# A change to a kernel

A Trainium2 kernel in raw Bass. Each change is traced through the code before it is run; then its result is given, and at the end why.

## The inputs

From the reference program:

~~~python
D_MODEL = 1024
BATCH = 1
SEQ = 2048
DEPTH = 1
DEC_BATCH = 1
DEC_SEQ = 32
PAST_LEN = 128
CHUNK = 64
QBLK = 128
MIX_WIDTH = D_MODEL
MLA_HEADS = 8
MLA_NOPE = 64
MLA_ROPE = 32
MLA_V = 64
Q_LORA = 384
KV_LORA = 256
ROPE_BASE = 10000.0
MLA_OUT = MLA_HEADS * MLA_V
MLA_IN = Q_LORA + KV_LORA + MLA_ROPE
MLA_SCALE = (MLA_NOPE + MLA_ROPE) ** -0.5
RWKV_HEADS = 8
RWKV_N = 64
RWKV_DIM = RWKV_HEADS * RWKV_N
DECAY_LORA = 64
AAA_LORA = 64
GATE_LORA = 128
RWKV_IN = 3 * RWKV_DIM + DECAY_LORA + AAA_LORA + GATE_LORA
IN_WIDTH = MLA_IN + RWKV_IN
N_GROUPS = 4
EXPERTS_PER_GROUP = 8
N_EXPERTS = N_GROUPS * EXPERTS_PER_GROUP
TOP_K = 2
D_EXPERT = 256
MOE_BLK = 256
LN_EPS = 1e-5
RMS_EPS = 1e-6
GN_EPS = 64e-5
NEG_INF = -1e30
DN_ALPHA = (2 * DEPTH) ** 0.25
DN_BETA = (8 * DEPTH) ** -0.25
kernel_name = "hybrid_mla_rwkv7_hmoe_stream_step"
F32 = jnp.float32
~~~

The reference program's inputs, by name, type and shape:

~~~text
x_prompt: float32 [1, 2048, 1024]
x_sample: float32 [1, 32, 1024]
cache_ckv: float32 [1, 1, 128, 256]
cache_kpe: float32 [1, 1, 128, 32]
state_wkv: float32 [1, 1, 8, 64, 64]
state_shift: float32 [1, 1, 1792]
w_in: float32 [1, 1024, 2464]
q_norm_g: float32 [1, 384]
kv_norm_g: float32 [1, 256]
w_uq: float32 [1, 384, 8, 96]
w_ukv: float32 [1, 256, 8, 128]
mu_shift: float32 [1, 1792]
w0: float32 [1, 512]
w2: float32 [1, 64, 512]
a0: float32 [1, 512]
a2: float32 [1, 64, 512]
g2: float32 [1, 128, 512]
k_k: float32 [1, 512]
k_a: float32 [1, 512]
r_k: float32 [1, 8, 64]
lnx_g: float32 [1, 512]
lnx_b: float32 [1, 512]
w_o: float32 [1, 1024, 1024]
ln1_g: float32 [1, 1024]
ln1_b: float32 [1, 1024]
w_gr: float32 [1, 1024, 4]
b_gr: float32 [1, 4]
w_er: float32 [1, 1024, 32]
b_er: float32 [1, 32]
w_eg: float32 [1, 32, 1024, 256]
w_eu: float32 [1, 32, 1024, 256]
w_ed: float32 [1, 32, 256, 1024]
ln2_g: float32 [1, 1024]
ln2_b: float32 [1, 1024]
~~~

## The kernel

This version passes the check below. Parts that the changes do not touch are left out, as marked.

~~~python
from contextlib import ExitStack
import numpy as np
import concourse.bass as bass
from concourse import mybir
F32 = mybir.dt.float32
I32 = mybir.dt.int32
ALU = mybir.AluOpType
ACT = mybir.ActivationFunctionType
AX = mybir.AxisListType
P = 128
D = 1024
SEQ, DEC, PAST = 2048, 32, 128
NT = SEQ // P + 1
TOK = NT * P
H = 8
NOPE, ROPE, VD = 64, 32, 64
QK = NOPE + ROPE
QL, KVL = 384, 256
CQ, CKV = QL // P, KVL // P
# ... lines 20 to 26 left out
NBLK = (ASSIGN + NE * (P - 1)) // P
# ... lines 28 to 117 left out
class Steps:
    def __init__(self, nc, ctx, name, names=None):
        self.sem = ctx.enter_context(nc.semaphore(name))
        self.name, self.names, self.seen = name, STEPS.get(name, ()) if names is None else names, 0
        self.per = len(self.names)
    def mark(self, ins, name):
        assert self.names[self.seen] == name, (self.name, self.seen, name)
        self.seen += 1
        ins.then_inc(self.sem, 1)
# ... lines 127 to 129 left out
    def done(self, turn, name):
        return self.per * (turn + 1) + self.names.index(name) + 1
class Dmas:
    def __init__(self, nc, ctx, name, n, start=0):
        self.sem = ctx.enter_context(nc.semaphore(name))
        self.n, self.start = n, start
    def go(self, ins):
        ins.then_inc(self.sem, 16)
    def done(self, turn):
        return 16 * self.n * (turn + 1 + self.start)
class Turn:
# ... lines 141 to 149 left out
    def _wait(self, counts, name, turn):
        v = self.known.get((counts.sem.name, name, turn))
# ... lines 152 to 154 left out
    def do(self, ins, name):
        self.own.mark(ins, name)
        self.eng.wait_ge(self.own.sem, self.own.done(self.i, name))
    def mark(self, ins, name):
        self.own.mark(ins, name)
    def w(self, steps, name):
        self._wait(steps, name, 0)
    def w0(self, steps, name):
        self._wait(steps, name, -1)
    def next_done(self, steps, name):
        self._wait(steps, name, 1)
# ... lines 166 to 204 left out
def layered(eng, count, stages, order):
    for _, _, steps, _ in stages:
        if steps is not None:
            eng.sem_inc(steps.sem, steps.per)
# ... lines 209 to 211 left out
        for letter, lag, steps, body in stages:
# ... lines 213 to 235 left out
def mixer(nc, io, scr):
    with ExitStack() as ctx:
        def sb(name, shape, dt=F32):
            return ctx.enter_context(nc.sbuf_tensor("mx_" + name, shape, dt))
        bank = [ctx.enter_context(nc.psum_tensor(f"mx_bank{b}", [P, 512], F32)) for b in range(8)]
# ... lines 241 to 247 left out
        ident = sb("ident", [P, P])
# ... lines 249 to 298 left out
        S = sb("S", [P, 4, VD])
# ... lines 300 to 313 left out
        ten, vec, act, pol = B["tensor"], B["vector"], B["scalar"], B["gpsimd"]
        oten, ovec, oact = (Steps(nc, ctx, "heads_" + n) for n in ("tensor", "vector", "scalar"))
        consts = Dmas(nc, ctx, "mx_consts", 13)
        w_part = [ctx.enter_context(nc.semaphore(f"mx_w_part{k}")) for k in range(5)]
        setup = ctx.enter_context(nc.semaphore("mx_setup"))
        passed = ctx.enter_context(nc.semaphore("mx_passed"))
        first_x, first_xT = (ctx.enter_context(nc.semaphore("mx_first_" + n)) for n in ("x", "xT"))
        biases = ctx.enter_context(nc.semaphore("mx_biases"))
# ... lines 322 to 339 left out
        def _(sp):
# ... lines 341 to 394 left out
            def rwkv(t):
                t.ahead((vec, "state_in", -1), (vec, "state", 0))
                i = t.i if isinstance(t.i, int) else sp.snap(t.i)
# ... lines 398 to 405 left out
            def heads_out(t):
                t.ahead((ovec, "gated", 0))
                col = bass.ds(t.i * P if isinstance(t.i, int) else sp.snap(t.i * P), P)
                yield
                t.w(ovec, "gated")
                rwkv_out.go(sp.dma_start(scr["rwT"].rearrange("(c p) n -> p c n", p=P)[:, :, col], ys[:]))
            layered(sp, NT, (("a", 0, None, project), ("b", 1, None, rwkv), ("c", 2, None, heads_out)), "abcabcaba")
            for d in (mla_out, rwkv_out, edge_out, state_out):
                sp.wait_ge(d.sem, d.done(NT - 1))
            sp.wait_ge(x_in.sem, x_in.done(NT + 1))
        @block.gpsimd
        def _(g):
# ... lines 418 to 420 left out
            g.wait_ge(consts.sem, consts.done(0))
# ... lines 422 to 442 left out
        def _(a):
            a.wait_ge(consts.sem, consts.done(0))
            a.activation(negh[:], par[:, 20:28], ACT.Copy, scale=0.5).then_inc(biases, 1)
            a.activation(mu1[:], mu, ACT.Copy, scale=-1.0, bias=1.0).then_inc(biases, 1)
            a.activation(own2[:, 0, :], lev0, ACT.Copy).then_inc(biases, 1)
            a.activation(own2[:, 1, :], incl, ACT.Copy).then_inc(biases, 1)
            a.activation(kah[:, 0, :], kac, ACT.Copy, scale=0.5).then_inc(biases, 1)
            a.activation(kah[:, 1, :], kac, ACT.Copy, scale=-0.5, bias=1.0).then_inc(biases, 1)
            a.wait_ge(biases, 6)
            a.wait_ge(setup, 5)
            for k in range(2):
                a.wait_ge(first_x, k + 1)
                a.activation(xT[:, 4 * k:4 * k + 4, :], b4[k], ACT.Copy).then_inc(first_xT, 1)
            def project(t):
# ... lines 457 to 467 left out
                for k, b, c0, c1 in GROUPS:
                    t.w(aten, f"pr_proj{k}")
                    t.mark(a.activation(pr[:, c0:c1, 1:P + 1], b4[b][:, 0:c1 - c0, :], ACT.Copy), f"pr{k}")
# ... lines 471 to 473 left out
                a.activation(edge[:, 0, :], pr[:, :, DEC], ACT.Copy)
                t.mark(a.activation(edge[:, 1, :], pr[:, :, P], ACT.Copy), "edges")
# ... lines 476 to 478 left out
                t.mark(a.activation(qn[:], b4[2], ACT.Copy), "q_nope")
                yield
                for k in range(2):
                    t.w(aten, f"x_transposed{k}")
                    t.mark(a.activation(xT[:, 4 * k:4 * k + 4, :], b4[k], ACT.Copy), f"xT{k}")
                    yield
                t.w(aten, "ckv_tokens")
                t.mark(a.activation(ckt[:], bank[2][:, 0:KVL + ROPE], ACT.Copy), "ckv_tokens")
            def rwkv(t):
# ... lines 488 to 490 left out
                def own(name, c0, c1):
                    for c in range(c0, c1):
                        ins = a.activation(u[:, c, :], pr[:, c, 1:P + 1], ACT.Copy, scale=mu1[:, c:c + 1])
# ... lines 494 to 535 left out
                t.mark(a.activation(gg[:], b4[6], ACT.Copy), "g_out")
                yield
                t.w(ten, "v_tokens")
                t.mark(a.activation(vt[:], b8[4], ACT.Copy), "v_tokens")
                yield
                t.w(ten, "b_tokens")
                t.mark(a.activation(bt[:], b8[7], ACT.Copy), "b_tokens")
                yield
                t.w(ten, "k_tokens")
                t.mark(a.activation(kt[:], b8[4], ACT.Copy), "k_tokens")
                yield
                for c in range(2):
                    t.w(ten, f"G{c}")
                    t.mark(a.activation(Gs[:, 4 * c:4 * c + 4, :], b8[4][:, 0:4, :], ACT.Copy), f"G{c}")
                    yield
                    t.w(ten, f"SA{c}")
                    t.mark(a.activation(SA[:, 4 * c:4 * c + 4, :], b8[5][:, 0:4, :], ACT.Copy), f"SA{c}")
# ... lines 553 to 556 left out
                t.mark(a.activation(ys[:], b4[7], ACT.Copy), "y")
                yield
                t.mark(a.activation(gk[:], gg[:], ACT.Copy), "g_kept")
# ... lines 560 to 572 left out
        def _(pe):
            pe.wait_ge(consts.sem, consts.done(0))
# ... lines 575 to 581 left out
            def transposed(k):
                for c in range(4):
                    ins = pe.transpose(b4[k][:, c, :], x[:, (4 * k + c) * P:(4 * k + c + 1) * P], ident[:, :])
                return ins
            pe.wait_ge(x_in.sem, x_in.done(0))
# ... lines 587 to 589 left out
            def project(t):
                first_tile = isinstance(t.i, int) and t.i == 0
# ... lines 592 to 600 left out
                for c in range(CKV):
# ... lines 602 to 609 left out
                for c in range(CKV):
                    ins = pe.matmul(b4[3][:, 3, :], rmsw[:, 1, :], sq5[:, CQ + c, :], start=(c == 0), stop=(c == CKV - 1))
# ... lines 612 to 647 left out
                for c in range(CKV):
                    pe.transpose(bank[2][:, c * P:(c + 1) * P], ckv[:, c, :], ident[:, :])
                t.mark(pe.transpose(bank[2][:, KVL:KVL + ROPE], kpe[:], ident[0:32, 0:32]), "ckv_tokens")
            heads = [(q, r, slice(64 * r, 64 * r + 64)) for q in range(4) for r in range(2)]
            blocks = [(4 * c + q, q, slice(64 * c, 64 * c + 64), hs) for c in range(2) for q, _, hs in heads]
            def by_halves(dst, w, src):
                pe.sem_inc(passed, 1)
                for r in range(2):
                    hs = slice(64 * r, 64 * r + 64)
# ... lines 657 to 669 left out
            def rwkv(t):
                def G(c):
                    pe.sem_inc(passed, 1)
                    for q in range(4):
                        k = 4 * c + q
                        for start in (True, False):
                            for r in range(2):
                                hs = slice(64 * r, 64 * r + 64)
# ... lines 678 to 689 left out
                def state_add(c):
                    pe.sem_inc(passed, 1)
                    for q in range(4):
                        k = 4 * c + q
                        for start in (True, False):
                            for r in range(2):
                                hs = slice(64 * r, 64 * r + 64)
# ... lines 697 to 702 left out
                def y(c):
                    for q in range(4):
                        k = 4 * c + q
                        for part in range(3):
                            for r in range(2):
                                hs = slice(64 * r, 64 * r + 64)
# ... lines 709 to 823 left out
        def _(v):
            v.wait_ge(consts.sem, consts.done(0))
            v.wait_ge(biases, 6)
            v.wait_ge(setup, 5)
            def project(t):
# ... lines 829 to 844 left out
                for c in range(CKV):
# ... lines 846 to 976 left out
                t.w(oact, "y_gain")
                do(v.tensor_tensor(ys[:], ys[:], bon[:], ALU.add), "y_bonus")
                t.w(act, "g_kept")
                do(v.tensor_tensor(ys[:], ys[:], gk[:], ALU.mult), "gated")
            layered(v, NT, (("a", 0, avec, project), ("b", 1, vec, rwkv), ("c", 2, ovec, heads_out)), VEC_ORDER)
def transposed_out(scr):
    return scr["attn"].rearrange("t n -> (t n)").rearrange("(n t) -> n t", t=TOK)
# ... lines 984 to 990 stand in the diff
    def groups(j):
        if j == NT - 1:
            return [(KT - 2, 2, DEC)]
        return [(k, min(4, j + 1 - k), P) for k in range(0, j + 1, 4)]
    chunks = [(j, h, g) for j in range(NT) for h in range(2) for g in range(len(groups(j)))]
    count = len(chunks)
    place = {c: n for n, c in enumerate(chunks)}
    def width(n):
        j, h, g = chunks[n]
        k0, k, last = groups(j)[g]
        return (k - 1) * P + last, g == len(groups(j)) - 1 and j < NT - 1
# ... lines 1002 to 1018 stand in the diff
        for n in range(steps):
            names += ahead(n + AHEAD) if n + AHEAD < count else []
            names += before(n) + (at(n) if n < count else []) + after(n)
        return names
    def none(n):
        return []
    def pv_names(n):
        first = sum(share.get(m, 0) for m in range(n))
        out = []
# ... lines 1028 to 1034 stand in the diff
    def sum_names(n):
        if n < LAG - 1 or n - LAG + 1 >= count or not ends(n - LAG + 1):
            return []
# ... lines 1038 to 1051 stand in the diff
            return ctx.enter_context(nc.sbuf_tensor("at_" + name, shape, dt))
        bank = [ctx.enter_context(nc.psum_tensor(f"at_bank{b}", [P, 512], F32)) for b in range(8)]
        ident = sb("ident", [P, P])
        lat = sb("lat", [P, CKV, KT * P])
        kT = [sb(f"kT{h}", [P, KT * P]) for h in range(2)]
        qT = [sb(f"qT{h}", [P, TOK]) for h in range(2)]
        w = sb("w", [P, CKV, 4 * 64])
        vals = sb("vals", [P, KT, P])
# ... lines 1060 to 1063 left out
        total = sb("total", [P, 1])
        rec = sb("rec", [P, 1])
        ones = sb("ones", [P, 64])
        wide = sb("wide", [P, 2, 64])
        recb = sb("recb", [P, P])
        zero = sb("zero", [P, 64])
        PQ = sb("PQ", [P, NP, 4 * P])
        PT = sb("PT", [P, NPT, 4, P])
# ... lines 1072 to 1078 stand in the diff
        o_out = Dmas(nc, ctx, "at_o_out", 1, 1)
# ... lines 1080 to 1099 stand in the diff
                t.ahead((ten, "V4", -1), (ten, last_scores, -1))
                i = t.i if isinstance(t.i, int) else sp.snap(t.i)
                heads = [bass.ds(2 * t.i + h if isinstance(t.i, int) else sp.snap(t.i * 2 + h), 1) for h in range(2)]
                yield
                t.w0(ten, "V4")
                for h, one in enumerate(heads):
# ... lines 1106 to 1111 stand in the diff
                q_in.go(sp.dma_start(qT[1][64:P, :], q1[0:NOPE]))
                q_in.go(sp.dma_start(qT[1][32:64, :], q1[NOPE:QK]))
            def stores(t, woven_in):
                t.ahead((vec, last_out, 0))
                rows = bass.ds(t.i * P if isinstance(t.i, int) else sp.snap(t.i * P), P)
                yield
                t.w(vec, last_out)
                o_out.go(sp.dma_start(attnT[rows, :], o_sb[:].rearrange("p a n -> p (a n)")))
            woven(sp, turns, None, None, loads, stores, "abab")
            sp.wait_ge(o_out.sem, o_out.done(turns - 1))
        @block.gpsimd
        def _(g):
# ... lines 1124 to 1127 left out
            g.memset(kT[1][0:32, :], 0.0).then_inc(setup, 1)
            g.memset(qT[1][0:32, :], 0.0).then_inc(setup, 1)
            g.wait_ge(setup, 6)
            def turn(t):
                for n in range(count):
# ... lines 1133 to 1141 left out
        def _(a):
            a.wait_ge(setup, 6)
            def turn(t):
                for n in range(5):
                    t.w(ten, f"K{n}")
                    wd = min(512, KT * P - 512 * n)
                    a.activation(kT[0][0:NOPE, 512 * n:512 * n + wd], bank[n][0:NOPE, 0:wd], ACT.Copy)
                    t.mark(a.activation(kT[1][64:P, 512 * n:512 * n + wd], bank[n][64:P, 0:wd], ACT.Copy), f"K{n}")
                for n in range(steps + 1):
                    if n < count:
# ... lines 1152 to 1155 left out
                        if n >= NP:
                            t.w(ten, f"PT{n - NP}")
                        bias = nms[:, j, h:h + 1]
                        b = bank[n % SB]
                        full = wd - 64 if corner else wd
                        ins = a.activation(PQ[:, n % NP, 0:full], b[:, 0:full], ACT.Exp, bias=bias, scale=SCALE,
                                           accum_out=sums[:, j, h, 1 + gi:2 + gi])
                        if corner:
# ... lines 1164 to 1181 stand in the diff
                k0 = groups(j)[gi][0]
                wd, _ = width(n)
                if n >= SB:
                    t.w(act, f"exp{n - SB}")
                t.mark(pe.matmul(bank[n % SB][:, 0:wd], qT[h][keys(h), j * P:(j + 1) * P],
                                 kT[h][keys(h), k0 * P:k0 * P + wd], start=True, stop=True), f"S{n}")
            def transposes(t, n):
                wd, corner = width(n)
                t.w(act, f"exp{n}")
                if n >= TB:
                    t.w(vec, f"PT{n - TB}")
                if corner:
                    t.w(pol, f"corner{n}")
                for c in range(0, wd, P):
                    rows = min(P, wd - c)
                    ins = pe.transpose(bank[SB + n % TB][0:rows, c:c + P], PQ[:, n % NP, c:c + rows], ident[:, :])
                t.mark(ins, f"PT{n}")
            def values(t):
                for j in range(NT):
                    gs = groups(j)
                    for gi, (k0, k, last) in enumerate(gs):
# ... lines 1203 to 1230 stand in the diff
                    t.mark(ins, f"K{n}")
                for n in range(5):
                    b = bank[5 + n % 3]
                    if n >= 3:
                        t.w(vec, f"V{n - 3}")
                    for k in range(4 * n, min(4 * n + 4, KT)):
                        for c in range(CKV):
                            ins = pe.matmul(b[:, (k % 4) * P:(k % 4 + 1) * P], lat[:, c, k * P:(k + 1) * P],
                                            w[:, c, P:2 * P], start=(c == 0), stop=(c == CKV - 1))
# ... lines 1240 to 1245 stand in the diff
                v = values(t)
                for n in range(steps):
                    if n + AHEAD < count:
# ... lines 1249 to 1256 stand in the diff
                    pass
            engine_loop(pe, ten, turns, turn)
        @block.vector
        def _(v):
            v.wait_ge(setup, 6)
            def maxima(t, n):
                j, h, gi = chunks[n]
                wd, corner = width(n)
                t.w(ten, f"S{n}")
                b = bank[n % SB]
# ... lines 1267 to 1276 left out
            def row_sum(t, n):
                j, h, gi = chunks[n]
                t.w(act, f"exp{n}")
                t.do(v.tensor_reduce(total[:], sums[:, j, h, 0:2 + gi], AX.X, ALU.add), f"sum{j}_{h}")
                t.do(v.reciprocal(rec[:], total[:]), f"sum_rec{j}_{h}")
                if h == 0:
                    if j > 0:
                        t.w(ten, f"recT{j - 1}")
                    else:
                        t.w0(ten, f"recT{NT - 1}")
                t.mark(v.tensor_scalar(wide[:, h, :], ones[:], rec[:, 0:1], None, ALU.mult), f"rec_wide{j}_{h}")
            def output(t, j):
# ... lines 1289 to 1295 stand in the diff
                    k = min(4, KT - 4 * n)
                    t.mark(v.tensor_copy(vals[:, 4 * n:4 * n + k, :],
                                         bank[5 + n % 3][:, 0:k * P].rearrange("p (a n) -> p a n", a=k)), f"V{n}")
                for n in range(AHEAD):
                    maxima(t, n)
                for n in range(steps + 1):
                    if n + AHEAD < count:
# ... lines 1303 to 1310 stand in the diff
                            j, _, g = chunks[n - NPT]
                            t.w(ten, f"PV{j}_{g}")
                        wd, _ = width(n)
                        full, rest = wd // P, wd % P
                        b = bank[SB + n % TB]
                        ins = v.tensor_copy(PT[:, n % NPT, 0:full, :], b[:, 0:full * P].rearrange("p (a n) -> p a n", a=full))
                        if rest:
# ... lines 1318 to 1320 left out
def router(nc, io, scr, keep):
    for name, shape in (("acc", (TOK + P, D)), ("hx", (TOK + P, D)), ("pairs", ((NBLK + 2) * P, 2))):
        scr[name] = nc.dram_tensor("scr_" + name, shape, F32, kind=_SCRATCH_KIND).ap()
    attnT = transposed_out(scr)
    oh, gate, lgs = keep["onehot"], keep["gate"], keep["logits"]
    with ExitStack() as ctx:
        def sb(name, shape, dt=F32):
            return ctx.enter_context(nc.sbuf_tensor("ro_" + name, shape, dt))
        bank = [ctx.enter_context(nc.psum_tensor(f"ro_bank{b}", [P, 512], F32)) for b in range(8)]
# ... lines 1330 to 1332 left out
        rows = sb("rows", [P, 2, D])
        small = sb("small", [P, NR + NG + EPG])
        bias, prio4, prio8 = small[:, 0:NR], small[:, NR:NR + NG], small[:, NR + NG:]
        ident = sb("ident", [P, P])
# ... lines 1337 to 1359 left out
        chosen = ctx.enter_context(nc.semaphore("ro_chosen"))
        exps = ctx.enter_context(nc.semaphore("ro_exps"))
        consts = Dmas(nc, ctx, "ro_consts", 7)
        at_in = Dmas(nc, ctx, "ro_at_in", 1)
        mix_in = Dmas(nc, ctx, "ro_mix_in", 1)
        x_in = Dmas(nc, ctx, "ro_x_in", 1)
        h_out = Dmas(nc, ctx, "ro_h_out", 1, 1)
        acc_out = Dmas(nc, ctx, "ro_acc_out", 1, 1)
        blank_out = Dmas(nc, ctx, "ro_blank_out", 2)
        blanked = ctx.enter_context(nc.semaphore("ro_blanked"))
        block = ctx.enter_context(nc.Block())
        @block.sync
        def _(sp):
            for dst, src, k in ((w_o, io["w_o"], KC), (w_r, io["w_r"], KC)):
                sp.dma_start(dst[:], src.rearrange("p (a n) -> p a n", a=k)).then_inc(consts.sem, 16)
            sp.dma_start(rows[:], io["ln1"].rearrange("(o a) n -> o a n", o=1).to_broadcast([P, 2, D])).then_inc(consts.sem, 16)
            sp.dma_start(small[:], io["small"].to_broadcast([P, NR + NG + EPG])).then_inc(consts.sem, 16)
            sp.dma_start(ident[:], io["ident"]).then_inc(consts.sem, 16)
# ... lines 1378 to 1382 left out
            for name in ("hx", "acc"):
                blank_out.go(sp.dma_start(scr[name][TOK:TOK + P, :], blank[:]))
            def tile(t):
                static = isinstance(t.i, int)
                return (bass.ds(t.i * P if static else sp.snap(t.i * P), P), bass.ds(t.i if static else sp.snap(t.i), 1))
            def proj(t, woven_in):
# ... lines 1389 to 1392 left out
                mix_in.go(sp.dma_start(mix_r[:], scr["rwT"].rearrange("(c p) n -> p c n", p=P)[:, :, col]))
# ... lines 1394 to 1397 left out
            def route(t, woven_in):
# ... lines 1399 to 1402 left out
                h_out.go(sp.dma_start(scr["hx"][col, :], h[:]))
                t.w(bact, "scaled")
                acc_out.go(sp.dma_start(scr["acc"][col, :], ha[:]))
            woven(sp, NT, None, None, proj, route, "abab")
            sp.wait_ge(h_out.sem, h_out.done(NT - 1))
            sp.wait_ge(acc_out.sem, acc_out.done(NT - 1))
            sp.wait_ge(blank_out.sem, blank_out.done(0))
        @block.gpsimd
        def _(g):
            g.memset(blank[:], 0.0).then_inc(blanked, 1)
            g.wait_ge(consts.sem, consts.done(0))
            def proj(t, woven_in):
# ... lines 1415 to 1418 left out
                t.mark(g.tensor_tensor(h[:], n[:], rows[:, 1, :], ALU.add), "h")
# ... lines 1420 to 1422 left out
        def _(a):
            a.wait_ge(consts.sem, consts.done(0))
# ... lines 1425 to 1431 left out
            def route(t, woven_in):
                t.w(apol, "h")
                t.left(acc_out)
                t.mark(a.activation(ha[:], h[:], ACT.Copy, scale=ALPHA), "scaled")
                for k in range(2):
                    t.w(bten, f"h_T{k}")
                    t.mark(a.activation(hT[:, 4 * k:4 * k + 4, :], b4[3 + k], ACT.Copy), f"h_T{k}")
# ... lines 1439 to 1445 left out
        def _(pe):
            pe.wait_ge(consts.sem, consts.done(0))
            def half(b, mix, k0, start):
                for k in range(4):
                    ins = pe.matmul(bank[1 + b][:, :], mix[:, k, :], w_o[:, k0 + k, b * 512:(b + 1) * 512],
# ... lines 1451 to 1462 left out
            def route(t, woven_in):
                t.w(apol, "h")
                for k in range(2):
                    for c in range(4):
                        ins = pe.transpose(b4[3 + k][:, c, :], h[:, (4 * k + c) * P:(4 * k + c + 1) * P], ident[:, :])
# ... lines 1468 to 1476 left out
        def _(v):
            v.wait_ge(consts.sem, consts.done(0))
            def proj(t, woven_in):
# ... lines 1480 to 1482 left out
                for b in range(2):
                    s = slice(b * 512, b * 512 + 512)
# ... lines 1485 to 1497 left out
                do(v.tensor_tensor(n[:], n[:], rows[:, 0, :], ALU.mult), "gain")
# ... lines 1499 to 1504 left out
            v.wait_ge(bvec.sem, bvec.done(NT - 1, "logits"))
            count = [0]
            def do(ins):
                count[0] += 1
                ins.then_inc(chosen, 1)
                v.wait_ge(chosen, count[0])
# ... lines 1511 to 1514 left out
            top, first, prob, gap, egap, share = (one[:, k, :] for k in range(6))
# ... lines 1516 to 1537 left out
            assert count[0] == ROUTE_GAP, count[0]
            v.wait_ge(exps, 2)
            do(v.tensor_scalar(share, egap, 1.0, None, ALU.add))
            do(v.reciprocal(share, share))
            tt(share, share, prob, ALU.mult)
            do(v.tensor_copy(gate[:, 0:NT], share))
            tt(gate[:, NT:2 * NT], egap, share, ALU.mult)
# ... lines 1545 to 1550 left out
def dispatch(nc, io, scr, keep):
    oh = keep["onehot"]
    table = scr["pairs"]
    row_gate = oh[:, 0:NBLK]
    with ExitStack() as ctx:
        def sb(name, shape, dt=F32):
            return ctx.enter_context(nc.sbuf_tensor("di_" + name, shape, dt))
# ... lines 1558 to 1562 left out
        cols = sb("cols", [P, 3, NT])
        cst = sb("cst", [P, 3, P])
        ident = cst[:, 0, :]
        both = sb("both", [P, NT * NE])
# ... lines 1567 to 1582 left out
        vec = ctx.enter_context(nc.semaphore("di_vec"))
        consts = ctx.enter_context(nc.semaphore("di_consts"))
        cleared = ctx.enter_context(nc.semaphore("di_cleared"))
        scattered = ctx.enter_context(nc.semaphore("di_scattered"))
        tok_in = ctx.enter_context(nc.semaphore("di_tok_in"))
        counted = ctx.enter_context(nc.semaphore("di_counted"))
        turned = ctx.enter_context(nc.semaphore("di_turned"))
# ... lines 1590 to 1593 left out
        def _(sp):
            sp.dma_start(nums[:], io["nums"].to_broadcast([P, KB + NBLK])).then_inc(consts, 16)
            sp.dma_start(cols[:], io["cols"].rearrange("p (a n) -> p a n", a=3)).then_inc(consts, 16)
# ... lines 1597 to 1611 left out
        def _(pe):
# ... lines 1613 to 1619 left out
            for k in range(2):
                ins = pe.transpose(ps[:, k * NBLK:(k + 1) * NBLK], tok[:, :, k], ident[0:NBLK, 0:NBLK])
            ins.then_inc(turned, 1)
        @block.vector
        def _(v):
# ... lines 1625 to 1638 left out
            do(v.tensor_copy(pair[:, :, 0].rearrange("p (s t) -> p s t", s=2), bm(cols[:, 0, :], 2)))
# ... lines 1640 to 1658 left out
            do(v.tensor_tensor(dest[:], dest[:], bm(cols[:, 1, :], 2), ALU.add))
            do(v.tensor_scalar(dest[:, 1, NT - 1:NT], dest[:, 1, NT - 1:NT], cols[:, 2, 0:1], None, ALU.add))
# ... lines 1661 to 1675 left out
            v.wait_ge(turned, 1)
            do(v.tensor_copy(keep["tokens"][:], ps[:, 0:NBLK]))
            do(v.tensor_copy(row_gate, ps[:, NBLK:2 * NBLK]))
def experts(nc, io, scr, keep):
    with ExitStack() as ctx:
        def sb(name, shape, dt=F32):
            return ctx.enter_context(nc.sbuf_tensor("ex_" + name, shape, dt))
        FC = FE // P
        bank = [ctx.enter_context(nc.psum_tensor(f"ex_bank{b}", [P, 512], F32)) for b in range(8)]
        b4 = [b[:, :].rearrange("p (a n) -> p a n", a=4) for b in bank]
        ident = sb("ident", [P, P])
# ... lines 1687 to 1691 left out
        started = ctx.enter_context(nc.semaphore("ex_started"))
# ... lines 1693 to 1700 left out
        const = Dmas(nc, ctx, "ex_const", 1)
        w_in = [Dmas(nc, ctx, f"ex_w_in{s}", 3, 1) for s in range(SLOTS)]
        ready = ctx.enter_context(nc.semaphore("ex_weights_ready"))
        x_in = [Dmas(nc, ctx, f"ex_x_in{s}", 1) for s in range(2)]
        y_add = [Dmas(nc, ctx, f"ex_y_add{s}", 1) for s in range(2)]
# ... lines 1706 to 1708 left out
        def _(sp):
            sp.dma_start(ident[:], io["ident"]).then_inc(const.sem, 16)
# ... lines 1711 to 1725 left out
            for s in range(SLOTS - 2, SLOTS):
                sp.wait_ge(w_in[s].sem, w_in[s].done(NE // SLOTS - 1))
                sp.sem_inc(ready, 1)
        @block.gpsimd
        def _(g):
# ... lines 1731 to 1734 left out
            def gathers(t):
                for s in range(2):
# ... lines 1737 to 1739 left out
                    x_in[s].go(g.indirect_dma_start(x[s][:], None, scr["hx"],
# ... lines 1741 to 1745 left out
            def add(t, s):
                if s == 1:
                    t.arrived(y_add[0])
                elif not (isinstance(t.i, int) and t.i == 0):
# ... lines 1750 to 1753 left out
                y_add[s].go(g.indirect_dma_start(scr["acc"], bass.IndirectOffsetOnAxis(ap=dest[s][:, 0:1], axis=0),
# ... lines 1755 to 1773 left out
            for s in range(2):
                g.wait_ge(y_add[s].sem, y_add[s].done(turns - 1))
        @block.scalar
        def _(a):
            def up(t, woven_in):
                for s in range(2):
                    for k in range(2):
                        t.w(aten, f"x_T{s}{k}")
                        t.mark(a.activation(xT[s][:, 4 * k:4 * k + 4, :], b4[2 * s + k], ACT.Copy), f"x_T{s}{k}")
# ... lines 1783 to 1788 left out
            def down(t, woven_in):
                for s in range(2):
                    t.w(bten, f"h_T{s}")
                    t.mark(a.activation(hT[s][:], b4[2][:, 0:FC, :], ACT.Copy), f"h_T{s}")
# ... lines 1793 to 1799 left out
                    a.activation(y[s][:, 0:512], bank[6][:, :], ACT.Copy, scale=gcol[s][:, 0:1])
                    t.mark(a.activation(y[s][:, 512:D], bank[7][:, :], ACT.Copy, scale=gcol[s][:, 0:1]), f"y{s}")
# ... lines 1802 to 1804 left out
        def _(pe):
# ... lines 1806 to 1808 left out
            def up(t, woven_in):
# ... lines 1810 to 1812 left out
                for s in range(2):
# ... lines 1814 to 1819 left out
                    for k in range(2):
                        for c in range(4):
                            ins = pe.transpose(b4[2 * s + k][:, c, :], xv[:, 4 * k + c, :], ident[:, :])
# ... lines 1823 to 1835 left out
            def down(t, woven_in):
                slots = [bass.ds(value("slot", t, s, SLOTS - 1), 1) for s in range(2)]
                yield
                for s in range(2):
# ... lines 1840 to 1842 left out
                    for m in range(FC):
                        ins = pe.transpose(b4[2][:, m, :], hid[s][:, m:FE:FC], ident[:, :])
# ... lines 1845 to 1868 left out
def combine(nc, io, scr, keep):
    NB = 4
    with ExitStack() as ctx:
        def sb(name, shape, dt=F32):
            return ctx.enter_context(nc.sbuf_tensor("co_" + name, shape, dt))
        rows = sb("rows", [P, 2, D])
# ... lines 1875 to 1879 left out
        rows_in = ctx.enter_context(nc.semaphore("co_rows_in"))
        eps_in = ctx.enter_context(nc.semaphore("co_eps_in"))
        r_in = [ctx.enter_context(nc.semaphore(f"co_r_in{k}")) for k in range(NB)]
        o_out = [ctx.enter_context(nc.semaphore(f"co_o_out{k}")) for k in range(NB)]
        halves, stats, rooted, inverted, centred, gained, done = (
            ctx.enter_context(nc.semaphore("co_" + name)) for name in
            ("halves", "stats", "rooted", "inverted", "centred", "gained", "done"))
        block = ctx.enter_context(nc.Block())
        def store(eng, t):
            eng.wait_ge(done, t + 1)
            eng.dma_start(io["y_out"][t * P:(t + 1) * P, :], o[t % NB][:]).then_inc(o_out[t % NB], 16)
        @block.sync
        def _(sp):
            sp.dma_start(eps[:], io["eps"]).then_inc(eps_in, 16)
            for t in range(NT):
# ... lines 1895 to 1897 left out
                sp.dma_start(r[k][:], scr["acc"][t * P:(t + 1) * P, :]).then_inc(r_in[k], 16)
        @block.vector
        def _(v):
# ... lines 1901 to 1910 left out
            def apply(t):
# ... lines 1912 to 1921 left out
                v.scalar_tensor_tensor(out=o[k][:], in0=o[k][:], scalar=rstd[k][:, 0:1], in1=rows[:, 1, :], op0=ALU.mult,
                                       op1=ALU.add).then_inc(done, 1)
# ... lines 1924 to 1930 left out
        def _(a):
            ln2 = io["ln2"].rearrange("(o a) n -> o a n", o=1).to_broadcast([P, 2, D])
            a.dma_start(rows[:], ln2).then_inc(rows_in, 16)
            a.wait_ge(eps_in, 16)
            for t in range(NT):
                k = t % NB
                a.wait_ge(stats, t + 1)
                if t >= NB:
                    a.wait_ge(done, t - NB + 1)
# ... lines 1940 to 1962 left out
    both = np.stack([np.concatenate([cos, cos], -1), np.concatenate([-sin, sin], -1)], 2)
# ... lines 1964 to 1970 left out
def _layout(a):
# ... lines 1972 to 1974 left out
    def rows(m):
# ... lines 1976 to 2019 left out
    before = (np.arange(P)[:, None] < np.arange(P)[None, :]).astype(f)
# ... lines 2021 to 2032 left out
def program(nc, io, scr):
    mixer(nc, io, scr)
    attention(nc, io, scr)
    with ExitStack() as ctx:
        def kept(name, cols, dt=F32):
            return ctx.enter_context(nc.sbuf_tensor("kept_" + name, [P, cols], dt))
        keep = dict(onehot=kept("onehot", 2 * NT * NE), gate=kept("gate", 2 * NT), logits=kept("logits", NT * NR),
                    rows=kept("rows", 2 * NT, I32), tokens=kept("tokens", NBLK, I32),
# ... lines 2041 to 2046 left out
_SCRATCH = dict(kpeT=(ROPE, TOK), ckvT=(KVL, TOK), qT=(H, QK, TOK), rwT=(512, TOK), attn=(TOK, 512), h=(TOK, D),
# ... lines 2048 to 2050 left out
_SCRATCH_KIND = "Internal"
# ... lines 2052 to 2059 left out
def kernel(**inputs):
# ... lines 2061 to 2063 left out
    io, arrays = {}, {}
    for name, a in _layout(inputs).items():
        arrays["in_" + name] = np.ascontiguousarray(a)
        io[name] = nc.dram_tensor("in_" + name, a.shape, mybir.dt.from_np(a.dtype), kind="ExternalInput").ap()
    for name, shape in _OUTS.items():
        io[name] = nc.dram_tensor("out_" + name, shape, F32, kind="ExternalOutput").ap()
    scr = {name: nc.dram_tensor("scr_" + name, shape, F32, kind=_SCRATCH_KIND).ap() for name, shape in _SCRATCH.items()}
    program(nc, io, scr)
    return _outputs(_run(nc, [arrays], core_ids=[0]).results[0])
~~~

## The check

Each version is built for the chip and then run in the instruction-level simulator with its race detector on. The run must end, and the outputs must be finite and agree with the reference within bounds. A version can fail by a data race, a semaphore race, a deadlock, NaN or inf, wrong values, a read of memory that it has not written, or a refusal by the build. The simulator fills memory that was never written with NaN and refuses most reads of bytes that still belong to an earlier tile.

## Change 1, to the kernel above

~~~diff
--- before.py
+++ after.py
@@ -984,7 +984,7 @@
 def attention(nc, io, scr):
     KT = SEQ // P + 2
     attnT = transposed_out(scr)
-    AHEAD, SB, TB = 4, 5, 2
+    AHEAD, SB, TB = 3, 4, 2
     LAG = 3
     NP, NPT = 4, 14
     BURST = 3
@@ -1002,17 +1002,22 @@
     def ends(n):
         return n == count - 1 or chunks[n + 1][:2] != chunks[n][:2]
     pairs = [(j, g, s) for j in range(NT) for g in range(len(groups(j))) for s in range(groups(j)[g][1])]
-    share, row_end = {}, {}
-    step, free = 0, 0
+    share, row_end, turned = {}, {}, {}
+    step, free = 0, {}
     for i, (j, g, s) in enumerate(pairs):
-        step = max(step, place[j, 1, g] + LAG, free)
+        step = max(step, place[j, 1, g] + LAG, free.get(j - 2, 0))
         while share.get(step, 0) == BURST:
             step += 1
         share[step] = share.get(step, 0) + 1
         if i + 1 == len(pairs) or pairs[i + 1][0] != j:
+            while step in row_end:
+                step += 1
+            if step not in share:
+                share[step] = 0
             row_end[step] = j
-            free = step + 2
-    steps = max(max(share) + 1, count)
+            turned[step + 1] = j
+            free[j] = step + 3
+    steps = max(max(share) + 2, count)
     last_use = {n: max(m for m in range(count) if m % NP == n % NP) for n in range(NP)}
     def in_order(ahead, before, at, after):
         names = [x for n in range(min(AHEAD, count)) for x in ahead(n)]
@@ -1028,7 +1033,7 @@
         for j, g, s in pairs[first:first + share.get(n, 0)]:
             if s == groups(j)[g][1] - 1:
                 out.append(f"PV{j}_{g}")
-        return out + ([f"recT{row_end[n]}"] if n in row_end else [])
+        return out + ([f"recT{turned[n]}"] if n in turned else [])
     def max_names(n):
         j, h, g = chunks[n]
         return [f"max{n}"] + ([f"rowmax{j}_{h}", f"negmax{j}_{h}"] if ends(n) else [])
@@ -1038,14 +1043,14 @@
         j, h, g = chunks[n - LAG + 1]
         return [f"sum{j}_{h}", f"sum_rec{j}_{h}", f"rec_wide{j}_{h}"]
     def out_names(n):
-        return [f"out_{row_end[n - 1]}"] if n - 1 in row_end else []
+        return [f"out_{turned[n - 1]}"] if n - 1 in turned else []
     KV = [f"K{n}" for n in range(5)]
     VV = [f"V{n}" for n in range(5)]
     ten_names = KV + VV + in_order(lambda n: [f"S{n}"], pv_names, lambda n: [f"PT{n}"], none)
     vec_names = VV + in_order(max_names, lambda n: sum_names(n) + out_names(n), lambda n: [f"PT{n}"], none)
     vec_names += out_names(steps)
     act_names = KV + [x for n in range(steps + 1) for x in
-                      ([f"exp{n}"] if n < count else []) + ([f"rec{row_end[n - 1]}"] if n - 1 in row_end else [])]
+                      ([f"exp{n}"] if n < count else []) + ([f"rec{turned[n - 1]}"] if n - 1 in turned else [])]
     pol_names = [f"corner{n}" for n in range(count) if width(n)[1]]
     with ExitStack() as ctx:
         def sb(name, shape, dt=F32):
@@ -1072,7 +1077,8 @@
         o_sb = sb("o_sb", [P, NT, P])
         ten, vec, act, pol = (Steps(nc, ctx, "attention_" + n, names) for n, names in (
             ("tensor", ten_names), ("vector", vec_names), ("scalar", act_names), ("gpsimd", pol_names)))
-        latents = Dmas(nc, ctx, "at_latents", 10)
+        latents = Dmas(nc, ctx, "at_latents", 7)
+        lat_in = [ctx.enter_context(nc.semaphore(f"at_lat_in{k}")) for k in range(5)]
         setup = ctx.enter_context(nc.semaphore("at_setup"))
         w_in = Dmas(nc, ctx, "at_w_in", 2 * CKV)
         q_in = Dmas(nc, ctx, "at_q_in", 3)
@@ -1080,20 +1086,27 @@
         block = ctx.enter_context(nc.Block())
         turns = H // 2
         last_out = f"out_{NT - 1}"
+        def summed(j):
+            return bank[6 + j % 2][:, 0:P]
+        def turned_sum(j):
+            return bank[6 + j % 2][:, P:2 * P]
         def keys(h):
             return slice(0, QK) if h == 0 else slice(0, P)
         @block.sync
         def _(sp):
             n = SEQ
             lt = scr["ckvT"].rearrange("(c p) n -> p c n", p=P)
-            sp.dma_start(lat[:, :, 0:n], lt[:, :, 0:n]).then_inc(latents.sem, 16)
-            sp.dma_start(lat[:, :, n:n + P], io["past_ckvT"].rearrange("p (c n) -> p c n", c=CKV)).then_inc(latents.sem, 16)
-            sp.dma_start(lat[:, :, n + P:n + 2 * P], lt[:, :, n:n + P]).then_inc(latents.sem, 16)
-            for h, r in ((0, slice(NOPE, QK)), (1, slice(32, 64))):
-                sp.dma_start(kT[h][r, 0:n], scr["kpeT"][:, 0:n]).then_inc(latents.sem, 16)
-                sp.dma_start(kT[h][r, n:n + P], io["past_kpeT"]).then_inc(latents.sem, 16)
-                sp.dma_start(kT[h][r, n + P:n + 2 * P], scr["kpeT"][:, n:n + P]).then_inc(latents.sem, 16)
-            sp.dma_start(ident[:], io["ident"]).then_inc(latents.sem, 16)
+            def first_loads():
+                for k in range(4):
+                    cols = slice(512 * k, 512 * k + 512)
+                    sp.dma_start(lat[:, :, cols], lt[:, :, cols]).then_inc(lat_in[k], 16)
+                sp.dma_start(lat[:, :, n:n + P], io["past_ckvT"].rearrange("p (c n) -> p c n", c=CKV)).then_inc(lat_in[4], 16)
+                sp.dma_start(lat[:, :, n + P:n + 2 * P], lt[:, :, n:n + P]).then_inc(lat_in[4], 16)
+                for h, r in ((0, slice(NOPE, QK)), (1, slice(32, 64))):
+                    sp.dma_start(kT[h][r, 0:n], scr["kpeT"][:, 0:n]).then_inc(latents.sem, 16)
+                    sp.dma_start(kT[h][r, n:n + P], io["past_kpeT"]).then_inc(latents.sem, 16)
+                    sp.dma_start(kT[h][r, n + P:n + 2 * P], scr["kpeT"][:, n:n + P]).then_inc(latents.sem, 16)
+                sp.dma_start(ident[:], io["ident"]).then_inc(latents.sem, 16)
             sp.sem_inc(o_out.sem, 16)
             last_scores = f"S{count - 1}"
             def loads(t, woven_in):
@@ -1106,6 +1119,8 @@
                     for c in range(CKV):
                         w_in.go(sp.dma_start(w[:, c, :].rearrange("p (k h n) -> p k h n", k=2, h=2)[:, :, h, :],
                                              io["w_ukv"][one][:, :, c * P:(c + 1) * P].rearrange("a p (k n) -> p (a k) n", k=2)))
+                if isinstance(t.i, int):
+                    first_loads()
                 t.w0(ten, last_scores)
                 q0, q1 = (scr["qT"][x].rearrange("a d n -> d (a n)") for x in heads)
                 q_in.go(sp.dma_start(qT[0][0:QK, :], q0))
@@ -1164,18 +1179,17 @@
                             ins = a.activation(PQ[64:P, n % NP, full:wd], b[64:P, full:wd], ACT.Exp, bias=bias[64:P],
                                                scale=SCALE, accum_out=sums[64:P, j, h, 0:1])
                         t.mark(ins, f"exp{n}")
-                    if n - 1 in row_end:
-                        j = row_end[n - 1]
+                    if n - 1 in turned:
+                        j = turned[n - 1]
                         t.w(ten, f"recT{j}")
                         if j > 0:
                             t.w(vec, f"out_{j - 1}")
                         else:
                             t.w0(vec, last_out)
-                        t.mark(a.activation(recb[:], bank[7][:, P:2 * P], ACT.Copy), f"rec{j}")
+                        t.mark(a.activation(recb[:], turned_sum(j), ACT.Copy), f"rec{j}")
             engine_loop(a, act, turns, turn)
         @block.tensor
         def _(pe):
-            pe.wait_ge(latents.sem, latents.done(0))
             pe.wait_ge(setup, 6)
             def scores(t, n):
                 j, h, gi = chunks[n]
@@ -1203,28 +1217,29 @@
                         m0, m1 = place[j, 0, gi], place[j, 1, gi]
                         t.w(vec, f"PT{m1}")
                         if gi == 0:
-                            if j > 0:
-                                t.w(vec, f"out_{j - 1}")
+                            if j > 1:
+                                t.w(vec, f"out_{j - 2}")
                             else:
-                                t.w0(vec, last_out)
+                                t.w0(vec, f"out_{NT - 1 - (NT - 1 - j) % 2}")
                         for s in range(k):
                             rows = last if s == k - 1 else P
                             end = gi == len(gs) - 1 and s == k - 1
                             for h, m in ((0, m0), (1, m1)):
-                                ins = pe.matmul(bank[7][64 * h:64 * h + 64, 0:P], vals[0:rows, k0 + s, 64 * h:64 * h + 64],
+                                ins = pe.matmul(summed(j)[64 * h:64 * h + 64], vals[0:rows, k0 + s, 64 * h:64 * h + 64],
                                                 PT[0:rows, m % NPT, s, :], start=(gi == 0 and s == 0), stop=end)
                             if s == k - 1:
                                 t.mark(ins, f"PV{j}_{gi}")
                             yield
             def row_rec(t, j):
                 t.w(vec, f"rec_wide{j}_1")
-                t.mark(pe.transpose(bank[7][:, P:2 * P], wide[:].rearrange("p a n -> p (a n)"), ident[:, :]), f"recT{j}")
+                t.mark(pe.transpose(turned_sum(j), wide[:].rearrange("p a n -> p (a n)"), ident[:, :]), f"recT{j}")
             def turn(t):
                 t.arrived(w_in)
                 t.w0(vec, last_out)
                 t.w0(act, f"exp{count - 1}")
                 for n in range(5):
                     wd = min(512, KT * P - 512 * n)
+                    pe.wait_ge(lat_in[n], 16 if n < 4 else 32)
                     for c in range(CKV):
                         ins = pe.matmul(bank[n][:, 0:wd], w[:, c, 0:P], lat[:, c, 512 * n:512 * n + wd],
                                         start=(c == 0), stop=(c == CKV - 1))
@@ -1240,6 +1255,7 @@
                     t.mark(ins, f"V{n}")
                 t.w(act, "K4")
                 t.w(vec, "V4")
+                pe.wait_ge(latents.sem, latents.done(0))
                 t.arrived(q_in)
                 for n in range(AHEAD):
                     scores(t, n)
@@ -1249,8 +1265,8 @@
                         scores(t, n + AHEAD)
                     for _ in range(share.get(n, 0)):
                         next(v)
-                    if n in row_end:
-                        row_rec(t, row_end[n])
+                    if n in turned:
+                        row_rec(t, turned[n])
                     if n < count:
                         transposes(t, n)
                 for _ in v:
@@ -1289,7 +1305,7 @@
                 t.w(act, f"rec{j}")
                 if j == 0:
                     t.left(o_out)
-                t.mark(v.tensor_tensor(o_sb[:, j, :], bank[7][:, 0:P], recb[:], ALU.mult), f"out_{j}")
+                t.mark(v.tensor_tensor(o_sb[:, j, :], summed(j), recb[:], ALU.mult), f"out_{j}")
             def turn(t):
                 for n in range(5):
                     t.w(ten, f"V{n}")
@@ -1303,8 +1319,8 @@
                         maxima(t, n + AHEAD)
                     if sum_names(n):
                         row_sum(t, n - LAG + 1)
-                    if n - 1 in row_end:
-                        output(t, row_end[n - 1])
+                    if n - 1 in turned:
+                        output(t, turned[n - 1])
                     if n < count:
                         t.w(ten, f"PT{n}")
                         if n >= NPT:
~~~

### Trace

1. Hunks in order.
   - `AHEAD, SB, TB = 3, 4, 2`: score banks become 0..3, transpose banks 4 and 5.
   - Schedule tables: `free` is per row, `turned` is new, `steps = max(share) + 2`.
   - Name lists: `recT`, `out_` and `rec` follow `turned`.
   - `latents` falls to 7 DMAs; five semaphores `lat_in` are added.
   - `summed(j)` and `turned_sum(j)`: bank 6 + j%2, columns 0:128 and 128:256.
   - Sync queue: the latent loads move into `first_loads`, called from `loads` when `t.i` is an int.
   - Scalar: `rec{j}` reads `turned_sum(j)`.
   - Tensor: the opening latents wait goes; waits on `lat_in[n]` and a later latents wait come; PV waits on `out_{j-2}`; `row_rec` runs one step later.
   - Vector: `output` reads `summed(j)` by `turned`.

2. Chunk places. Rows 0-3 have one group, 4-7 two, 8-11 three, 12-15 four, row 16 one, each for two heads. So `count` = 82: row 1 is chunks 2,3; row 4 is 8..11; row 8 is 24..29; row 12 is 48..55; row 15 is 72..79; row 16 is 80,81.

3. Schedule by hand (last PV step → `turned`): row 0: 4→5; 1: 6→7; 2: 8→9; 3: 11→12; 4: 14→15; 5: 18→19; 6: 23→24; 7: 27→28; 8: 32→33; 9: 39→40; 10: 45→46; 11: 51→52; 12: 59→60; 13: 67→68; 14: 75→76; 15: 84→85. Row 16 has its two pairs at 84 as well (1+2 = BURST). `while step in row_end` moves its end to 85, `share[85] = 0`, and `turned[86] = 16`. `steps` = 87.

4. Do the name lists match the marks? The tensor code at step n does the scores, `share[n]` PVs, `row_rec`, then transposes; `in_order` gives S, `pv_names` with `recT` last, then PT. Vector does max, sum, out, PT, the same order. The last output is at n = 87 = `steps`, which `vec_names += out_names(steps)` appends and `range(steps + 1)` reaches; scalar's `rec16` also falls at n = 87. `share[85] = 0` adds no PV and keeps `max(share)` at 85. The lists agree.

5. Are four score banks enough? `exp{n}` uses the row's negated maximum, so the first chunk of a four-chunk row needs S{n+3}. That is issued at tensor step n by `scores(t, n + AHEAD)` and waits `exp{n - 1}` (bank (n+3)%4 = (n-1)%4). `exp{n-1}` needs at most max{n+2}, taken at vector step n-1. No group count exceeds four, so there is no cycle, with no spare either.

6. Can the shared `wide` make a cycle? Vector's row sum for (j, 0) runs at step end+2 and waits `recT{j-1}`. The pairs (vector step, tensor step): j=1 (4,5); 2 (6,7); 3 (8,9); 4 (11,12); 5 (15,15); 6 (19,19); 7 (23,24); 8 (28,28); 9 (34,33); 10 (40,40); 11 (46,46); 12 (53,52); 13 (61,60); 14 (69,68); 15 (77,76); 16 (82,85).
   When tensor is one step ahead, it needs at step n `exp{n}`, whose maxima through n+3 precede the row sum, and `PT{n-2}`, already copied; then S{n+4} needs only `exp{n}`. This gets through.

7. The pair (82, 85) looks three steps apart. At tensor steps 82..85 there are no scores and no transposes, since n+3 and n are at least 82. The PVs there wait PT79 or PT81, copied by vector step 81, and `out_14`, at vector step 77. `recT15` waits `rec_wide15_1`, at vector step 81 (chunk 79 + 2). Everything precedes vector step 82, so this does not block.

8. PV of row j+2 waits `out_j`; could vector be held before that output? `free[j]` = row end + 3, and output j is at vector step row end + 2. Steps where a row sum waiting one step ahead meets an output: 6 (`out_0`) and 8 (`out_1`). Tensor steps 7 and 9 hold no PVs, only scores, recT and transposes; `recT1` and `recT2` come before those transposes. Their inputs `rec_wide1_1` (step 5) and `rec_wide2_1` (step 7) are earlier. Scalar at index 6 does `exp6`, then `rec0`, whose `recT0` was step 5. No cycle.

9. PT ring: vector's copy n waits the PV of chunk n-14. The latest relevant cases are 48 (PV done at step 56, copy at 62) and 67 (row 13, head 1, last group; PV done at 67, copy at 81). None runs ahead of what tensor can reach.

10. Bank conflicts. Row j's accumulation and `recT{j}` share one bank. The Trainium skill's PSUM page says a first matmul clears written bits over the whole bank in its quadrants. `recT{j}` comes at least one step after row j's last PV, and the concurrently open row j+1 is in the other bank, so no open sum is lost.
    Reads: scalar's `rec{j}` waits `recT{j}`; vector's `out_{j}` waits `rec{j}`, so the two readers do not overlap. Row j+2's first PV waits `out_{j}`, protecting both column ranges. `recb` is covered by `t.w(vec, f"out_{j - 1}")`.

11. Turn boundary. K uses banks 0..4 and V 5,6,7,5,6. Tensor waits `last_out` and `exp81` of the former turn; `last_out` is vector's last mark, after every PT copy from banks 4 and 5 and every output from 6 and 7. Before scores it waits `K4` and `V4`, covering bank 4 (now PT0) and 5 (PT1). The w0 names for rows 0 and 1 evaluate to `out_16` and `out_15`, the right parities.

12. Loads. `lat_in[0..3]` get one DMA each, awaited at 16; `lat_in[4]` gets two, awaited at 32, the full count. The Trainium skill's DMA page says only the full count means that all data landed; these are full counts. `latents`: 6 kT pieces + ident = 7, awaited at 112. K{n} reads columns 512n.., matching piece n; n=4 reads 2048:2304, both pieces. V follows all five waits. kT scores and ident transposes follow the latents wait. Scalar's writes to kT rows 0:64 of head 0 and 64:128 of head 1 miss the loaded rows 64:96 and 32:64, and the memsets miss them too.

13. Could moving the loads cause a startup cycle? `loads` waits `V4` of turn -1, so tensor must reach its initial increment; tensor no longer waits for latents before `engine_loop`, only for setup. The bodies of `engine_loop` and `woven` are left out, and so are some gpsimd setup lines.

14. Is `first_loads` emitted once? It depends on `loads` having an int `t.i` only in turn 0. `woven`'s body is left out. The printed `else sp.snap(...)` branches show that a looped form exists; a second static turn of `loads` would reload `kT` under running reads. Nothing printed shows one.

15. Weighing: the bank rotation, the name lists and the tight waits all close. The riskiest new access is row j+2's PV into bank 6 + j%2, closed by `t.w(vec, f"out_{j - 2}")`. The remaining doubt is the hidden `woven`, where a repeated static load would be a race. The forecast is a pass.

Verdict before the run: it passes the check (chance of passing: 85 in 100).

### Result

The version passed the check. It also gave the right result on a Trainium2 chip.

## Why change 1 passed

A near version failed with a data race:

~~~text
PsumBankConflict: PSUM bank conflict (core 0): Activation READ(at_bank7) and the earlier PE WRITE(at_bank7) both use PSUM bank 7, partitions 0-31, and nothing orders them: the earlier instruction is PE instruction #11439 and engine Activation is only synchronized with PE instructions through #11432.
Prior Instruction I-5053 :  PE Matmult out=[dt.float32@at_bank7_set+256:[[512, 64], [1, 128]]] in=[dt.float32@at_PT_set+1152:[[7168, 128], [1, 128]], dt.float32@at_vals_set+128:[[2304, 128], [1, 64]]] start_tensor_calc=False stop_tensor_calc=True tile_size=(128, 64) tile_position=(0, 0) 
[cut]
~~~

From that version to this one:

~~~diff
--- before.py
+++ after.py
@@ -985,5 +985,5 @@
     KT = SEQ // P + 2
     attnT = transposed_out(scr)
-    AHEAD, SB, TB = 4, 5, 2
+    AHEAD, SB, TB = 3, 4, 2
     LAG = 3
     NP, NPT = 4, 14
@@ -1088,5 +1088,7 @@
         last_out = f"out_{NT - 1}"
         def summed(j):
-            return bank[7][:, 2 * P * (j % 2):2 * P * (j % 2) + P]
+            return bank[6 + j % 2][:, 0:P]
+        def turned_sum(j):
+            return bank[6 + j % 2][:, P:2 * P]
         def keys(h):
             return slice(0, QK) if h == 0 else slice(0, P)
@@ -1185,5 +1187,5 @@
                         else:
                             t.w0(vec, last_out)
-                        t.mark(a.activation(recb[:], bank[7][:, P:2 * P], ACT.Copy), f"rec{j}")
+                        t.mark(a.activation(recb[:], turned_sum(j), ACT.Copy), f"rec{j}")
             engine_loop(a, act, turns, turn)
         @block.tensor
@@ -1231,5 +1233,5 @@
             def row_rec(t, j):
                 t.w(vec, f"rec_wide{j}_1")
-                t.mark(pe.transpose(bank[7][:, P:2 * P], wide[:].rearrange("p a n -> p (a n)"), ident[:, :]), f"recT{j}")
+                t.mark(pe.transpose(turned_sum(j), wide[:].rearrange("p a n -> p (a n)"), ident[:, :]), f"recT{j}")
             def turn(t):
                 t.arrived(w_in)
~~~

The easiest place to break is the overlap of one row's readout with the next row's accumulation. By the printed schedule, row 0's PV is at step 4, `recT0` at step 5, row 1's PVs at step 6, and `rec0` at scalar index 6. Row 1's PVs wait for their `PT` copies and for `out_15` of the turn before, so nothing orders them with `rec0`.

`return bank[6 + j % 2][:, 0:P]` and `turned_sum(j)` place both accesses of a row in a bank that the next row does not use. The wait `t.w(vec, f"out_{j - 2}")` protects that bank's reuse. `AHEAD, SB, TB = 3, 4, 2` frees bank 6, since transposes now use banks 4 and 5.

The near version kept all rows in bank 7, at different columns. Its message shows it: the write at offset 256, with `vals` offset 128, `PT` offset 1152 (slot 2, s = 1) and stop set, is row 1's last PV for head 0. The read is likely `rec0`, synchronized only through #11432. Disjoint columns do not help: the PSUM page's rule is bank × quadrant, and the message applies it to partitions 0-31. The page says such a collision is a hardware error; the near version on a chip: not run.

The trace in hindsight. Step 10 decided it: neighbouring rows lie in different banks and `out_{j}` guards reuse.



Step 9 is false in "67 (row 13, head 1, last group; PV done at 67". Chunk 67 is row 14, head 0, last group, done at step 75; its slot is copied at 81, so the order stands.

Steps 13 and 14 rest on the left-out `woven` and `engine_loop`; the pass settles the startup cycle and found no race from a repeated load.

To carry over. When accumulations of successive rows are made to overlap in PSUM, check that the reads of one row and the matmuls of the next use different banks or quadrants, because different columns of one bank still conflict unless a wait orders them.
